# A change to a kernel

A Trainium2 kernel in raw Bass. Each change is traced through the code before it is run; then its result is given, and at the end why.

## The inputs

From the reference program:

~~~python
D_MODEL = 1024
BATCH = 1
SEQ = 512
DEPTH = 2
CHUNK = 64
N_B_LAYERS = DEPTH // 2
N_A_LAYERS = DEPTH - N_B_LAYERS
SSM_EXPAND = 2
SSM_D_INNER = SSM_EXPAND * D_MODEL
SSM_HEAD_DIM = 64
SSM_HEADS = SSM_D_INNER // SSM_HEAD_DIM
SSM_GROUPS = 8
SSM_HEADS_PER_GROUP = SSM_HEADS // SSM_GROUPS
SSM_STATE = 128
SSM_CONV = 4
SSM_CONV_DIM = SSM_D_INNER + 2 * SSM_GROUPS * SSM_STATE
SSM_IN_DIM = 2 * SSM_D_INNER + 2 * SSM_GROUPS * SSM_STATE + SSM_HEADS
SSD_CHUNK = CHUNK
DT_MIN = 0.001
DT_MAX = 0.1
DIFF_HEAD_DIM = 64
DIFF_V_DIM = 2 * DIFF_HEAD_DIM
DIFF_HEADS = D_MODEL // DIFF_V_DIM
DIFF_WIDTH = DIFF_HEADS * DIFF_V_DIM
KV_DIM = DIFF_HEADS * 2 * DIFF_HEAD_DIM + DIFF_WIDTH
Q_BLOCK = 128
ALIBI_MAX_EXP = 8.0
EPS = 1e-5
DEPTH_2 = 1
N_META = 16
D_MIX = D_MODEL
D_POOL = D_MIX // 4
POOL_WINDOWS = (2, 4, 8, 16)
POOL_GROUPS = len(POOL_WINDOWS)
POOL_GW = D_POOL // POOL_GROUPS
D_CONV = D_MIX // 4
CONV_K = 31
D_RNN = D_MIX - D_POOL - D_CONV
RG_HEADS = 8
def setup_inputs(seed=0):
    out = dict(first_inputs(seed))
    for name, value in second_inputs(seed + 1).items():
        if name != "x":
            out[name + "_2"] = value
    return out
def setup_inputs(seed=0):
    import zlib
    import numpy as np
    out = dict(_drawn_inputs(seed))
    spreads = {}
    factors = {'a_conv_b': 4.003,
     'kv_norm_g': 2.69,
     'b_norm_g': 2.713,
     'b_sub_g': 3.797,
     'convb_dw_b_2': 5.932,
     'convb_ln_g_2': 3.73,
     'convb_ln_b_2': 8.0,
     'rg_b_a_2': 62.382,
     'rg_b_x_2': 36.152}
    for name, (base, spread) in spreads.items():
        noise = np.random.default_rng([zlib.crc32(name.encode()), seed]).standard_normal(out[name].shape)
        drawn = base * np.exp(spread * noise) if base else spread * noise
        out[name] = __import__('jax').numpy.asarray(drawn.astype(out[name].dtype))
    for name, factor in factors.items():
        out[name] = (out[name] * factor).astype(out[name].dtype)
    return out
~~~

## The kernel

This version passes the check below. Parts that the changes do not touch are left out, as marked.

~~~python
import math
from contextlib import ExitStack
import concourse.bass as bass
from concourse import mybir
ALU = mybir.AluOpType
ACT = mybir.ActivationFunctionType
AX = mybir.AxisListType
F32 = mybir.dt.float32
F32R = mybir.dt.float32r
P = 128
D = 1024
KT = D // P
SEQ = 512
META = 16
T2 = SEQ + META
HALF2 = T2 // 2
NT = SEQ // P
# ... lines 18 to 24 left out
DW_K = 31
# ... lines 26 to 44 left out
C_ANORM = C_GROUP + GW * GROUPS
C_KVN = C_ANORM + 8
C_BN = C_KVN + 8
C_FIN = C_BN + 8
C_MIX = C_FIN + 8
C_MLP = C_MIX + 8
C_SUBG = C_MLP + 8
C_DTB = C_SUBG + 1
C_ALOG = C_DTB + 1
C_PSC = C_ALOG + 1
C_DWW = C_PSC + 2
C_DWB = C_DWW + 2 * DW_K
C_LNG = C_DWB + 2
C_LNB = C_LNG + 2
C_RGW = C_LNB + 2
C_RGB = C_RGW + 16
# ... lines 61 to 64 left out
K_ID = 0
K_CAUSAL = K_ID + P
# ... lines 67 to 69 left out
NCONST = K_UPPER + 1
# ... lines 71 to 90 left out
class Steps:
# ... lines 92 to 100 left out
    def mark(self, ins):
        self(ins)
        self.wait()
# ... lines 104 to 109 left out
def ds(at, n):
    return bass.ds(at, n) if not isinstance(at, int) else slice(at, at + n)
TOKENS2 = [(0, 128), (128, 128), (256, 128), (384, 128), (512, META)]
LOG1P_TERMS = 7
def build(nc, t):
    with ExitStack() as ctx:
# ... lines 116 to 126 left out
        par = sb("par", [P, NPAR])
        con = sb("con", [P, NCONST])
# ... lines 129 to 137 left out
        cst = sb("cst", [P, 3])
        stat = sb("stat", [P, 96])
        psum = ctx.enter_context(nc.psum_tensor("psum", [P, 8, 512], F32))
# ... lines 141 to 144 left out
        def place(*shape, at=None):
            at = top[0] if at is None else at
            n = math.prod(shape)
            top[0] = at + n
            assert top[0] <= ARENA, top[0]
            v = arena[:, at:at + n]
# ... lines 151 to 155 left out
        one, eps1, eps2 = cst[:, 0:1], cst[:, 1:2], cst[:, 2:3]
        ident = con[:, K_ID:K_ID + P]
        causal = con[:, K_CAUSAL:K_CAUSAL + P]
        decay_in = place(HPG, NT, P, at=0)
# ... lines 160 to 167 left out
        DTS = top[0]
# ... lines 169 to 174 left out
        tok = place(3, NT, 32)
        gsq = place(2, SEQ, at=MIX)
        yoff = place(2, SEQ - P, at=MIX)
        x_tok = place(NT, D, at=0)
        dts = [place(SEQ, at=DTS + SEQ * i) for i in range(8)]
        meta_tok = place(D, at=MIX + 4 * SEQ)
        sq = place(2, T2, at=0)
# ... lines 182 to 184 left out
        asc = place(2 * P * 10, at=0)
        awt = place(10, P)
        aq = place(2, SEQ, at=KT * T2)
# ... lines 188 to 202 left out
        rr = place(T2, at=0)
# ... lines 204 to 214 left out
        ft = place(SEQ, at=6 * T2)
        fs = place(SEQ)
        osb = place(2, D, at=0)
        gout = place(D)
        scratch = place(D)
        S = {}
        for name in (
            "par_in con_in x_in0 x_in1 x_in2 x_in3 meta_in lam_in dist_in bd_in pw_in raw0 raw1 ab_in acs_out gout_in out0 out1 "
# ... lines 223 to 229 stand in the diff
            "sq_ready ss_ready nst_ready ah_ready al_ready nsd_ready nrs_ready nrb_ready nrt_ready bh_ready bl_ready "
            "sc_ready scs_ready mx_ready ex_ready w_ready wt_tp wt_ready vt_tp vt_ready sg_ready o_ready osd_ready "
            "on_ready ont_ready og_ready oh_ready ol_ready "
            "meta_sq s2_ready r1_ready rr_ready "
            "bg_ready tap0_ready dw_ready ln_tp ln_sd ln_shift ln_ready lnb_tp cs_ready pwm_ready xc0_ready "
            "sp_done tanh_done ln_stat xc_ready rg_ready rga_ready at_ready m2_ready mu_ready scan_ready ge_ready yc_ready "
# ... lines 236 to 240 left out
        def bank(i):
            return psum[:, i, :]
# ... lines 243 to 248 left out
        def stat_at(c, n=NT, rows=P):
            return stat[0:rows, c:c + n]
# ... lines 251 to 254 left out
        LAM, SLOPE, EA, LAMS = 72, 73, 74, 94
        N_SD, N_RS, N_R2 = 76, 82, 88
        @block.sync
        def _(sp):
# ... lines 259 to 263 left out
            def group(g):
                for j, c in enumerate(ssd_cols(g)):
                    load(g * 6 + (U_MAMBA + j), t["a_w_in"], 0, c)
            sp.dma_start(con[:, :], t["consts"]).then_inc(S["con_in"], 16)
# ... lines 268 to 297 left out
            for n, c in enumerate(IN2_TILES):
# ... lines 299 to 323 left out
        def _(pool):
            pool.dma_start(par[:, :], t["params"]).then_inc(S["par_in"], 16)
            pool.dma_start(meta_tok[0:META, :], t["meta_tokens_2"]).then_inc(S["meta_in"], 16)
            pool.wait_ge(S["dt_acs"], 1)
            pool.dma_start(t["acs"], dts[6][96:128, :]).then_inc(S["acs_out"], 16)
# ... lines 329 to 335 left out
            def exponents(s):
                pool.wait_ge(S["ab_in"], (s * 16 + 16).v)
                nc.gpsimd.tensor_copy(gacs.rearrange("p (c h) -> p c h", h=HPG), tok[:, 0, :, ds((s * HPG).v, HPG)]
                                      ).then_inc(S["pool_own"], 1)
                pool.wait_ge(S["pool_own"], (s + 1).v)
                nc.gpsimd.tensor_tensor(mix, decay_in, gacs.rearrange("p (c h) -> p h c", h=HPG).unsqueeze(3)
                                        .to_broadcast([P, HPG, NT, P]), ALU.subtract).then_inc(S["seg_ready"], 1)
            def add_squares(s):
                pool.wait_ge(S["gsq_ready"], (s + 1).v)
                nc.gpsimd.tensor_tensor(gsq[:, 0, :], gsq[:, 0, :], gsq[:, 1, :], ALU.add
                                        ).then_inc(S["gadd_ready"], 1)
            spread(Lin(0))
            pool.wait_ge(S["tok_ready"], 1)
# ... lines 349 to 367 left out
        def _(pe):
            mm, tp = nc.tensor.matmul, nc.tensor.transpose
            def tile_of(u, m, xh, xl, wide, k0=0, first=True, last=True, ks=range(KT), ready=None,
# ... lines 371 to 380 left out
                for i, k in enumerate(ks):
                    if ready is not None:
                        pe.wait_ge(S[ready[0]], ready[1] + i)
                    for n, (wv, xv) in enumerate(((w_hi, xh), (w_hi, xl), (w_lo, xh))):
                        for out, c0, cn in outs:
                            ins = mm(out, wv[:, u.par, k, :], xv[:, k0 + k, c0:c0 + cn],
                                     start=(first and begin and i == 0 and n == 0),
                                     stop=(last and end and i == len(ks) - 1 and n == 2), skip_group_check=True)
                if end:
                    ins.then_inc(S["unit_done"], 1)
            def sums(out, v, tiles, ready):
                for i, (c0, cn) in enumerate(tiles):
                    ins = mm(out[0:cn, i:i + 1], v[:, c0:c0 + cn], one, start=True, stop=True,
                             skip_group_check=True)
                ins.then_inc(ready, 1)
            def spread(out, col, tiles, ready):
                for i, (c0, cn) in enumerate(tiles):
                    ins = tp(out[:, c0:c0 + cn], col[0:cn, i:i + 1].to_broadcast([cn, P]), ident[0:cn, 0:cn])
                ins.then_inc(ready, 1)
            TOKENS1 = TOKENS2[:NT]
            pe.wait_ge(S["con_in"], 16)
            for k in range(KT):
# ... lines 403 to 407 left out
                for i in range(NT):
                    ins = tp(bank(2 + k % 4)[:, P * i:P * i + P], x_tok[:, i, P * k:P * k + P], ident)
                ins.then_inc(S["x_tp"], 1)
            tile_of(Lin(U_DT), Lin(0), a_hi, a_lo, False, ready=("x_lo", 1))
            pe.wait_ge(S["meta_in"], 16)
            for k in range(KT):
                ins = tp(bank(6)[:, META * k:META * k + META], meta_tok[0:META, P * k:P * k + P],
# ... lines 415 to 421 left out
            def ssd_turn(s):
# ... lines 423 to 425 left out
                for c in range(NT):
                    for j in range(2):
                        ins = tp(bank(4 + c // 2)[:, 256 * (c % 2) + P * j:256 * (c % 2) + P * j + P],
                                 sx[:, 2 + j, P * c:P * c + P], ident)
                ins.then_inc(S["tpx_ready"], 1)
                for c in range(NT - 1):
                    tp(bank(2)[:, P * c:P * c + P], sx[:, 0, P * c:P * c + P], ident)
                for c in range(NT):
                    ins = mm(bank(3)[:, P * c:P * c + P], sx[:, 0, P * c:P * c + P], sx[:, 1, P * c:P * c + P],
                             start=True, stop=True, skip_group_check=True)
                ins.then_inc(S["cb_ready"], 1)
            def ssd_states(s):
                pe.wait_ge(S["bt_ready"], (s + 1).v)
                pe.wait_ge(S["xw_ready"], (s + 1).v)
                for c in range(NT - 1):
                    ins = mm(bank(2 + c // 2)[:, 256 * (c % 2):256 * (c % 2) + 256], b_tok[:, c, :],
                             xend[:, c, :], start=True, stop=True, skip_group_check=True)
                ins.then_inc(S["st_ready"], 1)
            def ssd_y(s):
                pe.wait_ge(S["m_ready"], (s + 1).v)
                for c in range(NT):
                    for r in range(HPG):
                        mm(bank(4 + r // 2)[64 * (r % 2):64 * (r % 2) + 64, P * c:P * c + P],
                           xdt[:, c, 64 * r:64 * r + 64], mix[:, r, c, :],
                           start=True, stop=True, skip_group_check=True)
# ... lines 451 to 453 left out
                for c in range(1, NT):
                    for j in range(2):
                        ins = mm(bank(6 + j)[:, P * c:P * c + P], state[:, c - 1, P * j:P * j + P],
                                 sx[:, 1, P * c:P * c + P], start=True, stop=True, skip_group_check=True)
# ... lines 458 to 464 left out
            def group(g):
# ... lines 466 to 469 left out
                ssd_states(s)
                tile_of(u + 2, m + 2, a_hi, a_lo, False)
                ssd_y(s)
                tile_of(u + 3, m + 3, a_hi, a_lo, False)
                tile_of(u + 4, m + 4, a_hi, a_lo, False)
                group_sums(s)
# ... lines 476 to 490 stand in the diff
                group(Lin(3, 2, i))
            def wout(j, m, k, ks=range(KT)):
                tile_of(m * 2 + (U_WOUT + j), m + (M_WOUT + j % 2), b_hi, b_lo, False, k * KT, k == 0, k == 1, ks)
            def square_sums(n, v, b=7):
                pe.wait_ge(S["ss_ready"], n)
                sums(bank(b), v, TOKENS1, S["nst_ready"])
            def wout_first(j, k, ks=range(KT)):
                u = Lin(U_WOUT + 4 * k + j)
                pe.wait_ge(S["lo_ready"], (u + 1).v)
                for n in ks:
                    for i, (wv, xv) in enumerate(((w_hi, b_hi), (w_hi, b_lo), (w_lo, b_hi))):
                        ins = mm(bank((1, 0, 2, 3)[j]), wv[:, u.par, n, :], xv[:, k * KT + n, 0:SEQ],
                                 start=(k == 0 and n == 0 and i == 0), stop=(k == 1 and n == KT - 1 and i == 2),
                                 skip_group_check=True)
# ... lines 505 to 531 left out
            def scores(s, q):
                for i in range(2):
                    ins = mm(bank(2 + 2 * (q % 2) + i)[:, 0:P * (q + 1)],
                             aq[64 * i:64 * i + 64, s.par, P * q:P * q + P],
                             ak[64 * i:64 * i + 64, s.par, 0:P * (q + 1)],
                             start=True, stop=True, skip_group_check=True)
                ins.then_inc(S["sc_ready"], 1)
            def turn_weights(b, q0, q1, s):
                pe.wait_ge(S["w_ready"], (s * NT + q1).v)
                n = 0
                for q in range(q0, q1):
                    for k in range(q + 1):
                        ins = tp(bank(b)[:, P * n:P * n + P], asc[:, P * q * (q + 1) + P * k:][:, 0:P], ident)
                        n += 1
                ins.then_inc(S["wt_tp"], 1)
            def values(s, q):
                for k in range(q + 1):
                    ins = mm(bank(7)[:, P * q:P * q + P], awt[:, q * (q + 1) // 2 + k, :], avt[:, s.par, k, :],
                             start=(k == 0), stop=(k == q), skip_group_check=True)
                return ins
            def turn_v(n):
                pe.wait_ge(S["acc_read"], (n * 4 + (M_ATT + 2)).v)
                for k in range(NT):
                    ins = tp(bank(2)[:, P * k:P * k + P], afm[:, P * k:P * k + P], ident)
                ins.then_inc(S["vt_tp"], 1)
            def turn_out(f):
                pe.wait_ge(S["on_ready"], (f + 1).v)
                for k in range(NT):
                    ins = tp(bank(3)[:, P * k:P * k + P], aon[:, P * k:P * k + P], ident)
                ins.then_inc(S["ont_ready"], 1)
            def head(n, attend=True, finish=True):
                u, m, s, f = n * 4 + U_ATT, n * 4 + M_ATT, n - 1, n - 2
                first = n.reg is None and n.c == 0
                def proj(j, ks=range(KT)):
                    tile_of(u + j, m + j, *((a_hi, a_lo) if j < 2 else (b_hi, b_lo)), False, ks=ks,
                            ready={0: ("al_ready", 1), 2: ("bl_ready", 1)}.get(j) if first else None)
# ... lines 568 to 619 left out
            def bout(p, half, j, ks=range(4)):
# ... lines 621 to 624 left out
                for k in ks:
                    x = KT + 4 * half + k
                    for n, (wv, xv) in enumerate(((w_hi, b_hi), (w_hi, b_lo), (w_lo, b_hi))):
                        ins = mm(acc(m), wv[:, u.par, 2 * k + j, :], xv[:, x, 0:SEQ],
                                 start=(k == 0 and n == 0), stop=(k == 3 and n == 2), skip_group_check=True)
# ... lines 630 to 661 left out
            for k in range(KT):
                ins = mm(bank(5)[0:META, 0:1], sqm[:, k, :], one, start=(k == 0), stop=(k == KT - 1),
                         skip_group_check=True)
# ... lines 665 to 724 left out
            for j in range(2):
                for i, (c0, cn) in enumerate(TOKENS1):
                    ins = tp(bank(4 + j)[:, c0:c0 + cn], lnt[:, i, P * j:P * j + P], ident)
# ... lines 728 to 730 left out
            for j in range(2):
                for k in range(2):
                    ins = mm(bank(6 + j), pwt[:, k, j, :], dwo[:, k, 0:SEQ],
                             start=(k == 0), stop=(k == 1), skip_group_check=True)
            ins.then_inc(S["pwm_ready"], 1)
            pe.wait_ge(S["pool_ready"], 2)
            for j in range(2):
                ins = mm(bank(4 + j), bdw[:, j, :], plp[:, j, POOL_PAD + META:POOL_PAD + T2],
                         start=True, stop=True, skip_group_check=True)
# ... lines 740 to 750 left out
            for half in range(2):
                u0, m0 = U_MLP + 32 * half, M_MLP + 24 * half
                if half == 0:
                    tile_of(Lin(u0), Lin(m0), a_hi, a_lo, False, ready=("al_ready", KT + 1))
# ... lines 755 to 772 left out
            for i in range(NT):
                if i >= 2:
                    pe.wait_ge(S["o_done"], i - 1)
                for k in range(KT):
                    ins = tp(psum[:, 4 + 2 * (i % 2) + k // 4, P * (k % 4):P * (k % 4) + P],
# ... lines 778 to 780 left out
        def _(act):
            own = Steps(act, S["act_own"])
            ac = nc.scalar.activation
            def hi(u):
# ... lines 785 to 787 left out
                ac(w_hi[:, u.par, :, :], w_raw[:, u.par, :, :], ACT.Copy).then_inc(S["hi_ready"], 1)
            def whole(u):
                act.wait_ge(S[f"raw{u.par}"], (u.half * 16 + 16).v)
                for k in range(KT):
                    ins = ac(w_raw[:, u.par, k, :], w_raw[:, u.par, k, :], ACT.Copy, scale=gfm[:, k:k + 1])
                ins.then_inc(S["hi_ready"], 1)
            def root(out, in_, eps, scale, ready):
                ac(out, in_, ACT.Sqrt, scale=scale, bias=eps[0:out.shape[0], :]).then_inc(ready, 1)
            act.wait_ge(S["par_in"], 16)
            for k in range(KT):
# ... lines 798 to 800 left out
                ins = ac(a_hi[:, k, 0:SEQ], bank(2 + k % 4), ACT.Copy,
                         scale=par[:, C_ANORM + k:C_ANORM + k + 1])
                if k % 2:
                    ins = ac(h[:, k, META:T2], bank(2 + k % 4), ACT.Copy)
                ins.then_inc(S["x_hi"], 1)
            hi(Lin(1))
            for i in range(NT):
                ins = ac(b_hi[:, 2 * i:2 * i + 2, 0:SEQ], x_tok[:, i, :].rearrange("p (a b) -> p a b", a=2), ACT.Square,
                         accum_out=stat[:, X_SUM + i:X_SUM + i + 1])
# ... lines 810 to 815 left out
            ac(rt[:, 0:SEQ], bank(7), ACT.Copy).then_inc(S["rt_ready"], 1)
            def first_tap(g, j):
# ... lines 818 to 820 left out
                ac(conv[:, j % 2, :], pre[:, 3:3 + SEQ], ACT.Identity, scale=gconv[:, 5 * j + 3:5 * j + 4],
                   bias=gconv[:, 5 * j + 4:5 * j + 5]).then_inc(S["tap_ready"], 1)
# ... lines 823 to 830 left out
            def decays(s):
                act.wait_ge(S["seg_ready"], (s + 1).v)
                ac(mix, mix, ACT.Relu, scale=-1.0).then_inc(S["relu_done"], 1)
                act.wait_ge(S["cb_ready"], (s + 1).v)
                ac(b_tok.rearrange("p c n -> p (c n)"), bank(2)[:, 0:(NT - 1) * P],
                   ACT.Copy).then_inc(S["bt_ready"], 1)
                act.wait_ge(S["relu_done"], (s + 1).v)
                ac(mix, mix, ACT.Exp, scale=-1.0).then_inc(S["mexp_ready"], 1)
                ac(stat[:, DEC:DEC + 8].rearrange("p (h c) -> p h c", h=HPG),
                   decay_in[:, :, 1:3, P - 1], ACT.Exp).then_inc(S["dec_ready"], 1)
            def token_decays(s):
                for r in range(HPG):
                    rows = slice(64 * (r % 2), 64 * (r % 2) + 64)
                    ac(edec[rows, r // 2, :].rearrange("p (c l) -> p c l", l=P), decay_in[rows, r, 1:NT, :],
                       ACT.Exp).then_inc(S["e_ready"], 1)
# ... lines 846 to 851 left out
            def output_high(s):
                act.wait_ge(S["un_ready"], (s + 1).v)
                for j in range(2):
                    ac(row(b_hi, s * 2 + j, 0, SEQ), gun[:, j, :], ACT.Copy,
                       scale=ggate[:, 2 + j:3 + j]).then_inc(S["uh_ready"], 1)
# ... lines 857 to 873 left out
                hi(u + 6)
                silu(g, 3)
                silu(g, 4)
                group_root(s)
                output_high(s)
                hi(u + 7)
                silu(g, 5)
# ... lines 881 to 893 stand in the diff
            silu(g, 2)
            hi(u + 5)
            first_tap(g, 3)
            act.wait_ge(S["dt_acs"], 2)
            ac(dts[7][96:128, :], dts[7][96:128, :], ACT.Exp).then_inc(S["dt_endexp"], 1)
            silu(g, 3)
            hi(u + 6)
# ... lines 901 to 907 stand in the diff
                group(Lin(2, 2, i))
                group(Lin(3, 2, i))
            def squares_at(m, sq, ssq):
                return ssq if m.reg is None and m.c == 0 else sq[:, m.par, :]
            def wout_tile(m, j, prep=True):
                if prep:
                    hi(m * 2 + (U_WOUT + 4 + j))
# ... lines 915 to 917 left out
                ac(row(a_hi, m, 0, SEQ), row(h, m, META, T2), ACT.Copy,
                   scale=par[:, ds((m + C_KVN).v, 1)]).then_inc(S["ah_ready"], 1)
# ... lines 920 to 938 left out
            def b_operand(ks):
                for k in ks:
                    ac(b_hi[:, k, 0:SEQ], h[:, k, META:T2], ACT.Copy,
                       scale=par[:, C_BN + k:C_BN + k + 1]).then_inc(S["bh_ready"], 1)
# ... lines 943 to 948 left out
            ac(rt[:, 0:SEQ], bank(6), ACT.Copy).then_inc(S["nrt_ready"], 1)
            b_operand(range(4, KT))
            act.wait_ge(S["lam_sum"], 1)
            ac(stat_at(LAMS, 2), stat_at(LAMS, 2), ACT.Exp).then_inc(S["lam_exp"], 1)
            own.mark(ac(spl[:, 0, :], par[:, C_LAM:C_LAM + 4], ACT.Abs))
            ac(spl[:, 0, :], spl[:, 0, :], ACT.Exp, scale=-1.0).then_inc(S["sp_exp"], 1)
            ac(sqm, h[:, :, 0:META], ACT.Square).then_inc(S["meta_sq"], 1)
            def exps(s, q):
                n = P * (q + 1)
                act.wait_ge(S["mx_ready"], (s * NT + (q + 1)).v)
                own.mark(ac(stat_at(A_NB + 2 * q, 2), stat_at(A_MX + 2 * q, 2), ACT.Copy, scale=-0.125))
                for i in range(2):
                    part = asc[:, P * q * (q + 1) + n * i:P * q * (q + 1) + n * i + n]
                    ac(part, part, ACT.Exp, bias=stat_at(A_NB + 2 * q + i, 1), scale=0.125,
                       accum_out=stat_at(A_SUM + 2 * q + i, 1)).then_inc(S["ex_ready"], 1)
            def copy_weights(b, q0, q1, s, n):
                first, last = q0 * (q0 + 1) // 2, q1 * (q1 + 1) // 2
                act.wait_ge(S["wt_tp"], (s * 3 + n).v)
                ac(awt[:, first:last, :].rearrange("p a b -> p (a b)"), bank(b)[:, 0:P * (last - first)],
                   ACT.Copy).then_inc(S["wt_ready"], 1)
            def out_high(f):
                act.wait_ge(S["og_ready"], (f + 1).v)
                ac(row(b_hi, f + KT, 0, SEQ), aog, ACT.Copy, scale=spl[:, 5, 0:1]).then_inc(S["oh_ready"], 1)
            def attention_squares(s):
# ... lines 973 to 976 left out
                own.mark(ins)
                root(stat_at(O_SD), stat_at(O_SUM), eps1, 1.0 / P, S["osd_ready"])
            def head(n, attend=True, finish=True):
# ... lines 980 to 988 left out
                ac(avt[:, n.par, :, :].rearrange("p a b -> p (a b)"), bank(2), ACT.Copy
# ... lines 990 to 1024 left out
            def bout_tile(m):
                act.wait_ge(S["acc_read"], (m + (M_BOUT + 9)).v)
                ac(row(a_hi, m, META, T2), row(h, m, META, T2), ACT.Copy,
                   scale=col(gfm, m)).then_inc(S["yh_ready"], 1)
                ac(squares_at(m, sq, ssq)[:, 0:SEQ], row(h, m, META, T2), ACT.Square).then_inc(S["act_own"], 1)
                ac(squares_at(m, sq2, ssq2)[:, 0:SEQ], row(h, m, META, T2), ACT.Square,
                   scale=par[:, ds((m + C_FIN).v, 1)]).then_inc(S["s2_ready"], 1)
# ... lines 1032 to 1038 left out
            ac(stat[0:META, N_SD + 4:N_SD + 5], bank(5)[0:META, 0:1], ACT.Sqrt, scale=1.0 / D,
               bias=eps2[0:META, :]).then_inc(S["nsd_ready"], 1)
# ... lines 1041 to 1045 left out
            ac(rr[:, META:T2], bank(4), ACT.Copy).then_inc(S["rr_ready"], 1)
            ac(rr[:, 0:META], bank(7)[:, 0:META], ACT.Copy).then_inc(S["rr_ready"], 1)
            ac(rt[:, META:T2], bank(5), ACT.Copy).then_inc(S["rr_ready"], 1)
            def gate_sigmoids(j):
# ... lines 1050 to 1052 left out
                for a, c in enumerate((C_BA, C_BX)):
                    ac(halves(rtmp[:, 4 * (j % 2) + a, :]), psum[:, 4 + 2 * a:6 + 2 * a, 0:HALF2], ACT.Sigmoid,
                       bias=par[:, c + j:c + j + 1]).then_inc(S["rga_ready"] if a else S["act_own"], 1)
                own.n += 1
            def gate_exps(js):
                own.wait()
                act.wait_ge(S["sp_done"], 1)
                for j in js:
                    r = rtmp[:, 4 * (j % 2), :]
                    own.mark(ac(rtmp[:, 4 * (j % 2) + 2, :], r, ACT.Exp, scale=rga[:, 0, j:j + 1]))
                    ac(rtmp[:, 4 * (j % 2) + 3, :], r, ACT.Tanh, scale=rga[:, 1, j:j + 1]).then_inc(S["tanh_done"], 1)
# ... lines 1064 to 1074 left out
            def rnn_high(p):
                for j in (2 * p, 2 * p + 1):
                    act.wait_ge(S["yc_ready"], j + 1)
                    ac(b_hi[:, 4 + j, 0:SEQ], xc[:, j, META:T2], ACT.Copy).then_inc(S["yh_ready"], 1)
            def first_tap_long(j):
                act.wait_ge(S["acc_read"], M_IN2 + 2 * j + 2)
                at = C_DWW + DW_K * j + DW_K - 1
                ac(dwo[:, j, :], cu[:, j, DW_K - 1 + META:DW_K - 1 + T2], ACT.Identity, scale=par[:, at:at + 1],
                   bias=par[:, C_DWB + j:C_DWB + j + 1]).then_inc(S["tap0_ready"], 1)
            def first_tap_short(j):
                act.wait_ge(S["acc_read"], M_IN2 + 5 + j)
                at = C_RGW + 4 * j + 3
                ac(xc[:, j, :], cxp[:, 3:3 + T2], ACT.Identity, scale=par[:, at:at + 1],
                   bias=par[:, C_RGB + j:C_RGB + j + 1]).then_inc(S["xc0_ready"], 1)
# ... lines 1089 to 1112 left out
            for i in range(NT):
                ins = ac(lnt[:, i, :], bank(1 + 2 * (i // 2))[:, 256 * (i % 2):256 * (i % 2) + 256],
                         ACT.Identity, scale=stat_at(N_RS + i, 1), bias=stat_at(N_R2 + i, 1))
# ... lines 1116 to 1119 left out
            for j in range(2):
                ac(dwo[:, j, 0:SEQ], bank(4 + j), ACT.Silu,
                   scale=par[:, C_LNG + j:C_LNG + j + 1],
                   bias=par[:, C_LNB + j:C_LNB + j + 1]).then_inc(S["cs_ready"], 1)
# ... lines 1124 to 1127 left out
            for j in range(2):
                ac(b_hi[:, 2 + j, 0:SEQ], bank(6 + j), ACT.Copy
                   ).then_inc(S["yh_ready"], 1)
            act.wait_ge(S["poolm_ready"], 1)
            for j in range(2):
                ac(b_hi[:, j, 0:SEQ], bank(4 + j), ACT.Copy,
                   scale=par[:, C_PSC + j:C_PSC + j + 1]).then_inc(S["yh_ready"], 1)
            rnn_high(0)
            rnn_high(1)
            def out2_tile(m):
# ... lines 1138 to 1140 left out
                ac(row(a_hi, m, 0, SEQ), row(h, m, META, T2), ACT.Copy,
                   scale=par[:, ds((m + C_MLP).v, 1)]).then_inc(S["ah_ready"], 1)
# ... lines 1143 to 1151 left out
            ac(rt[:, 0:SEQ], bank(4), ACT.Copy
# ... lines 1153 to 1171 left out
            for i in range(NT):
                act.wait_ge(S["otp_ready"], i + 1)
                own.mark(ac(scratch, psum[:, 4 + 2 * (i % 2):6 + 2 * (i % 2), :].rearrange("p a b -> p (a b)"),
# ... lines 1175 to 1177 left out
        def _(dve):
            own = Steps(dve, S["dve_own"])
            tt, ts, stt, cp = (nc.vector.tensor_tensor, nc.vector.tensor_scalar, nc.vector.scalar_tensor_tensor,
# ... lines 1181 to 1190 left out
            def log1p_start(e, w, z, z2, out):
                own.mark(ts(w, e, 2.0, None, ALU.add))
                own.mark(nc.vector.reciprocal(w, w))
                own.mark(tt(z, e, w, ALU.mult))
                own.mark(tt(z2, z, z, ALU.mult))
                own.mark(ts(out, z2, 1.0 / (2 * LOG1P_TERMS + 1), None, ALU.mult))
            def log1p_terms(z2, out, ks):
                for k in ks:
                    own.mark(stt(out, out, 1.0 / (2 * k + 1), z2, ALU.add, ALU.mult))
            def log1p_end(z, mx, out):
                own.mark(stt(out, out, 1.0, z, ALU.add, ALU.mult))
                own.mark(stt(out, out, 2.0, mx, ALU.mult, ALU.add))
            nc.vector.memset(stat[:, :], 1.0).then_inc(S["consts_set"], 1)
# ... lines 1204 to 1210 left out
            own(ts(spl[:, 5, 0:1], par[:, C_SUBG:C_SUBG + 1], 1.0 - LAMBDA_INIT, None, ALU.mult))
            for k in range(KT):
# ... lines 1213 to 1215 left out
                stt(a_lo[:, k, 0:SEQ], bank(2 + k % 4), par[:, C_ANORM + k:C_ANORM + k + 1],
# ... lines 1217 to 1222 left out
            dve.wait_ge(S["meta_tp"], 1)
            cp(h[:, :, 0:META], bank(6)[:, 0:KT * META].rearrange("p (a b) -> p a b", a=KT)
               ).then_inc(S["meta_cp"], 1)
            rows = slice(96, 128)
            d = [v[rows, :] for v in dts]
            lo(Lin(2))
            dve.wait_ge(S["rt_ready"], 1)
# ... lines 1230 to 1236 stand in the diff
                    own(cp(gconv[:, :], par[:, ds((g * GW + C_GROUP).v, 20)]))
                dve.wait_ge(S["unit_done"], (g * 6 + (U_MAMBA + j + 1)).v)
                if j < 4:
                    if g.reg is not None or g.c + j > 0:
                        dve.wait_ge(S["pre_silu"], (g * 4 + j).v)
                    tt(pre[:, 3:3 + SEQ], acc(m), rt[:, 0:SEQ], ALU.mult).then_inc(S["acc_read"], 1)
                    return
                dve.wait_ge(S["silu_done"], (n - 1).v)
                tt(conv[:, j % 2, :], acc(m), rt[:, 0:SEQ], ALU.mult).then_inc(S["acc_read"], 1)
            def taps_of(g, j):
                c = conv[:, j % 2, :]
                w = [gconv[:, 5 * j + k:5 * j + k + 1] for k in range(3)]
                dve.wait_ge(S["tap_ready"], (g * 4 + (j + 1)).v)
                own.mark(stt(c, pre[:, 2:2 + SEQ], w[2], c, ALU.mult, ALU.add))
                own.mark(stt(c, pre[:, 1:1 + SEQ], w[1], c, ALU.mult, ALU.add))
                stt(c, pre[:, 0:SEQ], w[0], c, ALU.mult, ALU.add).then_inc(S["pre_silu"], 1)
            g, u = Lin(0), Lin(U_MAMBA)
# ... lines 1254 to 1277 stand in the diff
                         ALU.subtract, ALU.mult)
            ins.then_inc(S["dt_acs"], 1)
# ... lines 1280 to 1290 stand in the diff
                    dve.wait_ge(S["ul_ready"], s.v)
                own(cp(ggate[:, :], par[:, ds((s * GW + (C_GROUP + 20)).v, 4)]))
                cp(gtok[:, :, :, :], tok[:, 1:3, :, ds((s * HPG).v, HPG)]).then_inc(S["gt_ready"], 1)
            def weigh_x(s):
                dve.wait_ge(S["gt_ready"], (s + 1).v)
                dve.wait_ge(S["tpx_ready"], (s + 1).v)
                xt = psum[:, 4:6, :].rearrange("p b (c r f) -> p (b c) r f", c=2, r=HPG)
                own(tt(xdt.rearrange("p c (r f) -> p c r f", r=HPG), xt,
                       gtok[:, 0, :, :].unsqueeze(3).to_broadcast([P, NT, HPG, 64]), ALU.mult))
                own(tt(xend.rearrange("p c (r f) -> p c r f", r=HPG), xt[:, 0:NT - 1],
                       gtok[:, 1, 0:NT - 1, :].unsqueeze(3).to_broadcast([P, NT - 1, HPG, 64]), ALU.mult))
                dve.wait_ge(S["cb_ready"], (s + 1).v)
                tt(cb, bank(3).rearrange("p (c l) -> p c l", c=NT),
                   causal.unsqueeze(1).to_broadcast([P, NT, P]), ALU.mult).then_inc(S["xw_ready"], 1)
            def weigh_pairs(s):
                dve.wait_ge(S["xw_ready"], (s + 1).v)
                dve.wait_ge(S["mexp_ready"], (s + 1).v)
                tt(mix, mix, cb.unsqueeze(1).to_broadcast([P, HPG, NT, P]), ALU.mult).then_inc(S["m_ready"], 1)
            def states(s):
                dve.wait_ge(S["st_ready"], (s + 1).v)
                dve.wait_ge(S["dec_ready"], (s + 1).v)
                own.mark(cp(state[:, 0, :], bank(2)[:, 0:256]))
                for c in (1, 2):
                    dec = stat[:, DEC + c - 1:DEC + 8:2].unsqueeze(2).to_broadcast([P, HPG, 64])
                    own.mark(tt(state[:, c, :].rearrange("p (r f) -> p r f", r=HPG),
                                state[:, c - 1, :].rearrange("p (r f) -> p r f", r=HPG), dec, ALU.mult))
                    ins = tt(state[:, c, :], state[:, c, :], bank(2 + c // 2)[:, 256 * (c % 2):256 * (c % 2) + 256],
                             ALU.add)
                    if c == 1:
                        own.mark(ins)
                    else:
                        ins.then_inc(S["s_ready"], 1)
            def output(s):
# ... lines 1324 to 1326 left out
                for j in range(2):
                    own(stt(y[:, j, :], sx[:, 2 + j, :], ggate[:, j:j + 1], bank(4 + j), ALU.mult, ALU.add))
                own.wait()
                own.mark(tt(y[:, :, P:SEQ], y[:, :, P:SEQ], yoff, ALU.add))
# ... lines 1331 to 1335 left out
            def normed(s):
                dve.wait_ge(S["grb_ready"], (s + 1).v)
                tt(gun, y, bank(7).unsqueeze(1).to_broadcast([P, 2, SEQ]), ALU.mult).then_inc(S["un_ready"], 1)
            def output_low(s):
                dve.wait_ge(S["uh_ready"], (s * 2 + 2).v)
                for j in range(2):
                    ins = stt(row(b_lo, s * 2 + j, 0, SEQ), gun[:, j, :], ggate[:, 2 + j:3 + j],
# ... lines 1343 to 1389 left out
            def add_squares(m, n, base):
# ... lines 1391 to 1395 left out
                tt(ssq[:, 0:n], ssq[:, 0:n], sq[:, m.par, 0:n], ALU.add).then_inc(S["ss_ready"], 1)
            def wout_tile(m, u, out):
                dve.wait_ge(S["unit_done"], (u + 1).v)
                tt(row(h, m, META, T2), row(h, m, META, T2), out, ALU.add).then_inc(S["acc_read"], 1)
# ... lines 1400 to 1402 left out
                stt(row(a_lo, m, 0, SEQ), row(h, m, META, T2), par[:, ds((m + C_KVN).v, 1)],
# ... lines 1404 to 1412 left out
            def b_operand(ks):
                for k in ks:
                    dve.wait_ge(S["bh_ready"], k + 1)
                    stt(b_lo[:, k, 0:SEQ], h[:, k, META:T2], par[:, C_BN + k:C_BN + k + 1],
# ... lines 1417 to 1423 left out
            own.mark(tt(lamp, lv[:, :, 0, :], lv[:, :, 1, :], ALU.mult))
            nc.vector.tensor_reduce(stat_at(LAMS, 2), lamp, AX.X, ALU.add).then_inc(S["lam_sum"], 1)
# ... lines 1426 to 1434 left out
            def biased(s, q):
                n, at = P * (q + 1), P * q * (q + 1)
                dve.wait_ge(S["sc_ready"], (s * NT + (q + 1)).v)
                for i in range(2):
                    ins = stt(asc[:, at + n * i:at + n * i + n], dist[:, SEQ - n:SEQ], stat_at(SLOPE, 1),
                              bank(2 + 2 * (q % 2) + i)[:, 0:n], ALU.mult, ALU.add)
                ins.then_inc(S["scs_ready"], 1)
                dve.wait_ge(S["scs_ready"], (s * NT + (q + 1)).v)
                nc.vector.tensor_reduce(stat_at(A_MX + 2 * q, 2), asc[:, at:at + 2 * n].rearrange(
                    "p (a b) -> p a b", a=2), AX.X, ALU.max).then_inc(S["mx_ready"], 1)
            def weigh(s, q):
                n, at = P * (q + 1), P * q * (q + 1)
# ... lines 1447 to 1450 left out
                stt(asc[:, at:at + n], asc[:, at:at + n], stat_at(A_RC + 2 * q, 1), asc[:, at + n:at + 2 * n],
                    ALU.mult, ALU.add).then_inc(S["w_ready"], 1)
# ... lines 1453 to 1460 left out
            def normed_values(s):
                dve.wait_ge(S["osd_ready"], (s + 1).v)
                own.mark(nc.vector.reciprocal(stat_at(O_RS), stat_at(O_SD)))
                tt(aon.rearrange("p (a b) -> p a b", a=NT), bank(7).rearrange("p (a b) -> p a b", a=NT),
                   stat_at(O_RS).unsqueeze(2).to_broadcast([P, NT, P]), ALU.mult).then_inc(S["on_ready"], 1)
# ... lines 1466 to 1510 left out
            ts(rga[:, 1, :], spl[:, 4, :], 8.0, None, ALU.mult).then_inc(S["sp_done"], 1)
# ... lines 1512 to 1551 left out
            def add_square_pair(m):
# ... lines 1553 to 1556 left out
                tt(ssq2[:, 0:SEQ], ssq2[:, 0:SEQ], sq2[:, m % 2, 0:SEQ], ALU.add).then_inc(S["ss_ready"], 1)
# ... lines 1558 to 1589 left out
            def long_tap():
                j, k = taps.pop(0)
                src = cu[:, j, DW_K - 1 - k + META:DW_K - 1 - k + T2]
                at = C_DWW + DW_K * j + DW_K - 1 - k
# ... lines 1594 to 1603 left out
            def short_conv(j):
                c = xc[:, j, :]
                for k in (2, 1, 0):
# ... lines 1607 to 1612 left out
                    at = C_RGW + 4 * j + k
# ... lines 1614 to 1622 left out
            def scans(j0):
# ... lines 1624 to 1633 left out
                for j in (j0, j0 + 1):
                    b = 4 * (j % 2)
                    own.upto(n + 3 + j - j0)
                    nc.vector.tensor_tensor_scan(xc[:, j, :], rtmp[:, b + 2, :], rtmp[:, b + 1, :], 0.0,
                                                 ALU.mult, ALU.add).then_inc(S["scan_ready"], 1)
# ... lines 1639 to 1675 left out
            def layer_norm_shift():
                dve.wait_ge(S["ln_sd"], 1)
                own.mark(nc.vector.reciprocal(stat_at(N_RS), stat_at(N_SD)))
                stt(stat_at(N_R2), bnag[:, :, 0], -1.0, stat_at(N_RS), ALU.mult, ALU.mult).then_inc(S["ln_shift"], 1)
# ... lines 1680 to 1744 left out
            def out2_tile(m):
# ... lines 1746 to 1749 left out
                tt(hm, hm, acc(m + M_OUT2), ALU.add).then_inc(S["acc_read"], 1)
# ... lines 1751 to 1777 left out
            def down(m, half, prep=True):
# ... lines 1779 to 1783 left out
                tt(hm, hm, acc(m + (M_MLP + 24 * half + 16)), ALU.add).then_inc(S["acc_read"], 1)
# ... lines 1785 to 1819 left out
def constants():
    import numpy as np
    con = np.zeros((P, NCONST), np.float32)
# ... lines 1823 to 1826 left out
    for t in range(2):
        for half in range(2):
            w = windows[half, t]
            rows = slice(64 * half, 64 * half + 64)
# ... lines 1831 to 1845 left out
    par = np.zeros((P, NPAR), np.float32)
# ... lines 1847 to 1856 left out
    for at, name in ((C_ANORM, "a_norm_g"), (C_KVN, "kv_norm_g"), (C_BN, "b_norm_g"), (C_FIN, "final_norm_g"),
                     (C_MIX, "mix_norm_g_2"), (C_MLP, "mlp_norm_g_2"), (C_SUBG, "b_sub_g"), (C_PSC, "pool_scale_2"),
                     (C_DWB, "convb_dw_b_2"), (C_LNG, "convb_ln_g_2"), (C_LNB, "convb_ln_b_2"),
                     (C_RGB, "rg_conv_b_2"), (C_BA, "rg_b_a_2"), (C_BX, "rg_b_x_2"), (C_LAM, "rg_lambda_2")):
# ... lines 1861 to 1869 left out
    for at, name, n in ((0, "pool_w_2", 4), (2, "rg_w_a_2", 8), (6, "rg_w_x_2", 8)):
# ... lines 1871 to 1888 left out
~~~

## The check

Each version is built for the chip and then run in the instruction-level simulator with its race detector on. The run must end, and the outputs must be finite and agree with the reference within bounds. A version can fail by a data race, a semaphore race, a deadlock, NaN or inf, wrong values, a read of memory that it has not written, or a refusal by the build. The simulator fills memory that was never written with NaN and refuses most reads of bytes that still belong to an earlier tile.

## Change 1, to the kernel above

~~~diff
--- before.py
+++ after.py
@@ -223,7 +223,7 @@
             "hi_ready lo_ready unit_done acc_read part_done "
             "act_own dve_own pool_own seg_ready relu_done "
             "consts_set x_tp x_hi x_lo x_cp meta_tp meta_cp xsum_ready xsd_ready rs_ready rb_ready rt_ready "
-            "dt_pre dt_exp dt_acs dt_endexp dt_tok dt_tp tok_ready gt_ready tap_ready "
+            "dt_pre dt_x dt_exp dt_tok dt_cum dt_acs dt_endexp dt_tp tok_ready gt_ready tap_ready "
             "pre_silu silu_done mexp_ready dec_ready e_ready tpx_ready cb_ready bt_ready xw_ready m_ready "
             "st_ready s_ready y_ready u_ready gsq_ready gadd_ready gst_ready gsd_ready grs_ready grb_ready un_ready uh_ready "
             "ul_ready "
@@ -476,15 +476,30 @@
                 tile_of(u + 5, m + 5, a_hi, a_lo, False, ks=range(6))
                 group_spread(s)
                 tile_of(u + 5, m + 5, a_hi, a_lo, False, ks=range(6, KT))
-            for j in range(1, 6):
+            def first_group(j):
                 tile_of(Lin(U_MAMBA + j), Lin(M_MAMBA + j), a_hi, a_lo, False)
+            def turn_steps(v, at, ready=None):
+                for c in range(NT):
+                    ins = tp(bank(6)[:, at + 32 * c:at + 32 * c + 32], v[96:128, P * c:P * c + P],
+                             con[96:128, K_ID + 96:K_ID + 128])
+                if ready:
+                    ins.then_inc(S[ready], 1)
+            first_group(1)
+            pe.wait_ge(S["dt_pre"], 1)
+            pe.wait_ge(S["meta_cp"], 1)
+            turn_steps(dts[0], 0, "dt_x")
+            first_group(2)
+            first_group(3)
             pe.wait_ge(S["dt_tok"], 1)
-            pe.wait_ge(S["meta_cp"], 1)
-            for n, v in enumerate((dts[6], dts[5], dts[7])):
-                for c in range(NT):
-                    ins = tp(bank(6)[:, P * n + 32 * c:P * n + 32 * c + 32], v[96:128, P * c:P * c + P],
-                             con[96:128, K_ID + 96:K_ID + 128])
-            ins.then_inc(S["dt_tp"], 1)
+            for c in range(NT):
+                ins = mm(bank(7)[96:128, P * c:P * c + P], tok[:, 1, c, :], causal, start=True, stop=True,
+                         skip_group_check=True)
+            ins.then_inc(S["dt_cum"], 1)
+            first_group(4)
+            first_group(5)
+            pe.wait_ge(S["dt_endexp"], 1)
+            turn_steps(dts[6], 0)
+            turn_steps(dts[7], P, "dt_tp")
             group(Lin(1))
             with pe.Fori(0, 3) as i:
                 group(Lin(2, 2, i))
@@ -881,13 +896,13 @@
             g, u = Lin(0), Lin(U_MAMBA)
             hi(u + 2)
             first_tap(g, 0)
-            act.wait_ge(S["dt_pre"], 1)
-            own.mark(ac(dts[1][96:128, :], dts[0][96:128, :], ACT.Abs, bias=par[96:128, C_DTB:C_DTB + 1]))
-            ac(dts[1][96:128, :], dts[1][96:128, :], ACT.Exp, scale=-1.0).then_inc(S["dt_exp"], 1)
-            ac(stat[96:128, EA:EA + 1], par[96:128, C_ALOG:C_ALOG + 1], ACT.Exp).then_inc(S["dt_exp"], 1)
             silu(g, 0)
             hi(u + 3)
             first_tap(g, 1)
+            act.wait_ge(S["dt_x"], 1)
+            own.mark(ac(dts[1][:, 0:P], bank(6)[:, 0:P], ACT.Abs))
+            ac(dts[1][:, 0:P], dts[1][:, 0:P], ACT.Exp, scale=-1.0).then_inc(S["dt_exp"], 1)
+            ac(stat[96:128, EA:EA + 1], par[96:128, C_ALOG:C_ALOG + 1], ACT.Exp).then_inc(S["dt_exp"], 1)
             silu(g, 1)
             hi(u + 4)
             first_tap(g, 2)
@@ -901,7 +916,7 @@
             silu(g, 4)
             hi(u + 7)
             act.wait_ge(S["dt_tp"], 1)
-            ac(tok.rearrange("p a b c -> p (a b c)"), bank(6)[:, 0:3 * P], ACT.Copy).then_inc(S["tok_ready"], 1)
+            ac(tok[:, 0, :, :].rearrange("p b c -> p (b c)"), bank(6)[:, 0:P], ACT.Copy).then_inc(S["tok_ready"], 1)
             silu(g, 5)
             group(Lin(1))
             with act.Fori(0, 3) as i:
@@ -1230,7 +1245,7 @@
             dve.wait_ge(S["unit_done"], 1)
             tt(d[0], psum[rows, 0, :], rt[rows, 0:SEQ], ALU.mult).then_inc(S["acc_read"], 1)
             dve.wait_ge(S["acc_read"], 1)
-            ts(d[2], d[0], par[rows, C_DTB:C_DTB + 1], 0.0, ALU.add, ALU.max).then_inc(S["dt_pre"], 1)
+            ts(d[0], d[0], par[rows, C_DTB:C_DTB + 1], None, ALU.add).then_inc(S["dt_pre"], 1)
             def evacuate_in(g, j):
                 n, m = g * 6 + j, g * 6 + (M_MAMBA + j)
                 if j == 0:
@@ -1254,24 +1269,25 @@
             evacuate_in(g, 0)
             lo(u + 2)
             taps_of(g, 0)
-            dve.wait_ge(S["dt_exp"], 2)
-            log1p_start(d[1], d[3], d[3], d[4], d[5])
             evacuate_in(g, 1)
             lo(u + 3)
+            e, pos, z, z2 = (dts[i][:, 0:P] for i in (1, 2, 3, 4))
+            step = tok[:, 1, :, :].rearrange("p b c -> p (b c)")
+            dve.wait_ge(S["dt_x"], 1)
+            own(ts(pos, bank(6)[:, 0:P], 0.0, None, ALU.max))
             taps_of(g, 1)
-            log1p_terms(d[4], d[5], range(LOG1P_TERMS - 1, 3, -1))
+            dve.wait_ge(S["dt_exp"], 2)
+            log1p_start(e, z, z, z2, step)
             evacuate_in(g, 2)
             lo(u + 4)
+            log1p_terms(z2, step, range(LOG1P_TERMS - 1, 0, -1))
+            own.mark(stt(step, step, 1.0, z, ALU.add, ALU.mult))
+            stt(step, step, 2.0, pos, ALU.mult, ALU.add).then_inc(S["dt_tok"], 1)
             taps_of(g, 2)
-            log1p_terms(d[4], d[5], range(3, 0, -1))
-            log1p_end(d[3], d[2], d[5])
             evacuate_in(g, 3)
             lo(u + 5)
-            own.mark(ts(d[0], d[5], stat[rows, EA:EA + 1], -1.0, ALU.mult, ALU.mult))
-            for c in range(NT):
-                ins = nc.vector.tensor_tensor_scan(d[6][:, P * c:P * c + P], cst[rows, 0:1].to_broadcast([32, P]),
-                                                   d[0][:, P * c:P * c + P], 0.0, ALU.mult, ALU.add)
-            ins.then_inc(S["dt_acs"], 1)
+            dve.wait_ge(S["dt_cum"], 1)
+            ts(d[6], bank(7)[rows, :], stat[rows, EA:EA + 1], -1.0, ALU.mult, ALU.mult).then_inc(S["dt_acs"], 1)
             dve.wait_ge(S["dt_acs"], 1)
             for c in range(NT):
                 ins = ts(d[7][:, P * c:P * c + P], d[6][:, P * c:P * c + P], d[6][:, P * c + P - 1:P * c + P], -1.0,
@@ -1280,11 +1296,12 @@
             taps_of(g, 3)
             evacuate_in(g, 4)
             lo(u + 6)
-            dve.wait_ge(S["dt_endexp"], 1)
-            tt(d[7], d[7], d[5], ALU.mult).then_inc(S["dt_tok"], 1)
             evacuate_in(g, 5)
             lo(u + 7)
-            dve.wait_ge(S["tok_ready"], 1)
+            dve.wait_ge(S["dt_tp"], 1)
+            tt(tok[:, 2, :, :].rearrange("p b c -> p (b c)"), bank(6)[:, P:2 * P], step, ALU.mult
+               ).then_inc(S["dt_tok"], 1)
+            dve.wait_ge(S["dt_tok"], 2)
             dve.wait_ge(S["acs_out"], 16)
             def group_columns(s):
                 if s.reg is not None or s.c > 0:
~~~

### Trace

1. Hunks in order.
 - Names: `dt_x` and `dt_cum` are new, and the other `dt_` names are reordered.
 - PE: `turn_steps` transposes `dts[0]` into bank 6 columns 0:128. A matmul of `tok[:, 1]` with `causal` goes to bank 7, partitions 96:128. `dts[6]` and `dts[7]` are turned later into bank 6 columns 0:256.
 - ACT: Abs/Exp now work on `dts[1][:, 0:P]` with 128 partitions, after `dt_x`. The final copy fills `tok[:, 0]` only.
 - DVE: the bias add is in place in `d[0]`. The softplus series is token-major, its result in `tok[:, 1]`. The scan is replaced by a read of bank 7. `tok[:, 2]` is a product from bank 6.
 - DVE waits: `dt_endexp` and `tok_ready` are removed, and `dt_x`, `dt_tp`, `dt_tok` 2 and `dt_cum` are added.

2. Is the arithmetic the same? `d[0]` = x + bias on heads 96:128. Chunk c turns [32,128] into [128,32], at columns 32c, so four chunks fill 0:128, which matches `tok`'s (NT, 32). ACT gives exp(-|x|), and `pos` is max(x,0). `log1p_start` is called with w and z both `z`, as before. The terms run k = 6 down to 1, the same six as the old ranges 6..4 and 3..1. The last two `stt` lines are `log1p_end` written out. The result is softplus.

3. Does the matmul replace the scan? out[h,l] = sum over t of step[t,h]*causal[t,l]. `cb` has B tokens on rows (lhsT is `sx[:, 0]`) and C tokens on columns and is multiplied by the same `causal`, so the mask keeps t <= l. Each c has its own start=True and its own 128 columns, so the sum restarts per chunk, as the four scans did. A later first_mm clears bits, not data, so the finished columns stay. Multiplying by `EA` and -1 afterwards is the same because `EA` is constant per head. `EA` is ready at `dt_exp` 2, which DVE waits for. The values agree.

4. Are the operands legal? K=128, M=32, N=128, output at partition 96, one bank. The Trainium skill's TensorE page permits output column starts 0/32/64/96. DVE reads PSUM rows 96:128 with a scalar on rows 96:128. The product of bank 6 and `step` has a single PSUM input. PSUM writes come from PE only. Nothing here is refused by those rules.

5. Does bank 6 still hold the meta transposes? PE waits `meta_cp` 1 before the first `turn_steps`, so DVE's read is over. For the second use PE waits `dt_endexp`. ACT reached that after its marked Abs and after `dt_acs` 2, while DVE's `pos` read, counted by `own(...)`, is waited on by the next `own.mark` long before `dt_acs`. Both old reads are closed.

6. Is bank 7 free? ACT's `rt` copy read it; DVE waited `rt_ready` 1 and later gives `dt_tok` 1, which PE waits for. After `dt_cum`, DVE reads bank 7 and increments `dt_acs` to 1, then waits for 1 before the second increment. ACT's `dt_endexp` follows `dt_acs` 2 and PE waits for it before group 1. Which banks `acc` takes is left out. `U_DT` lands in bank 0.

7. Can the new order block? First trip: PE finishes unit j=1 and needs only `dt_pre` and `meta_cp`, both given earlier by DVE. DVE passes `evacuate_in(g, 1)`, `lo(u + 3)` and `dt_x`, then `taps_of(g, 1)`, which needs ACT's `first_tap(g, 1)`, placed before ACT's own `dt_x` wait. ACT then gives `dt_exp` 2.
 Middle: PE needs weights u+2 and u+3 for `first_group(2)` and `(3)`; both `lo` calls precede the series. DVE needs only unit j=2 for `evacuate_in(g, 2)`, then `hi(u + 4)`, which follows `silu(g, 1)`. `dt_tok` reaches 1, PE gives `dt_cum`. DVE gets there past `evacuate_in(g, 3)`, whose unit is issued before PE's wait, and past `hi(u + 5)`, issued before ACT's `dt_acs` 2 wait.
 Last: `first_group(4)` and `(5)` use `lo(u + 4)` and `lo(u + 5)`, both earlier. `dt_endexp` is given, `dt_tp` follows, then DVE raises `dt_tok` to 2. No cycle appears.

8. Do semaphores mix increments? `dt_tok` comes from DVE only, and its second increment is behind `dt_tp`, so PE's wait for 1 is met by the first alone. `dt_x` and `dt_cum` have one increment each. `dt_exp` has two from ACT and is awaited at 2.

9. Same-engine hazards: DVE's late read of `step` is after `dt_cum`, which follows PE's wait on DVE's own `dt_tok` 1, so the write has completed. `gtok` reads `tok[:, 1:3]` after `dt_tok` 2. `tok[:, 0]` is read by Pool after `tok_ready`. The dropped `tok_ready` wait on DVE covered slices that DVE now writes itself. The dropped `dt_endexp` wait is covered by `dt_tp`, since PE waited for it.

10. Who owned partitions 0:96 of `dts[1..4]`? Any full-height buffer alive there would already have met rows 96:128. `meta_tok` occupies only rows 0:16 and may alias `dts`. PE read it before the `dt_x` transposes, and the PSUM page states matmuls complete in program order, so `dt_x` covers ACT and DVE. `tok[:, 1]` is written earlier than before; the places between `DTS` and `tok` are left out, so an alias with `dts` cannot be tested, and none is shown.

11. Do two engines meet in bank 6? After `dt_x`, ACT reads columns 0:128 for Abs while DVE reads the same for `pos`. After `dt_tp`, ACT reads 0:128 and DVE 128:256. Nothing orders either pair. The PSUM page says read against read in one bank and quadrant collides on silicon. In program terms DVE stands behind `lo(u + 3)` or `lo(u + 7)`, each after the matching `hi`, while ACT has only `first_tap` or nothing in between, so the reads tend to fall apart in time, though no wait enforces it. As memory accesses these are two reads, which change no bytes. This stays an open risk of B.

12. Later writers: ACT's `tok[:, 0]` read of bank 6 precedes its Relu and Exp for group 1. These lead to `mexp_ready`, `m_ready` and PE's next bank 6 writes. The `acs` DMA out of `dts[6]` is covered by `acs_out` 16 on DVE.

13. Weighing: values, progress, counts and all write orders close. The riskiest new access is the PE write of bank 7 rows 96:128, closed by `pe.wait_ge(S["dt_tok"], 1)` before it and by `dve.wait_ge(S["dt_cum"], 1)` after it. The shared reads of bank 6 remain the one possible fault, dependent on read pairs being reported. The forecast is a pass.

Verdict before the run: it passes the check (chance of passing: 69 in 100).

### Result

The version failed with a data race.

~~~text
PsumBankConflict: PSUM bank conflict (core 0): DVE READ(psum) and the earlier Activation READ(psum) both use PSUM bank 6, partitions 0-31, and nothing orders them: the earlier instruction is Activation instruction #27 and engine DVE is only synchronized with Activation instructions through #25.
Prior Instruction I-4184 : ACT Activation wait:S[dt_x]>=1 out=[dt.float32@arena_set+9219:[[14248, 128], [1, 128]]] in=[dt.float32@psum_set+3072:[[4096, 128], [1, 128]], 0, 1, 0] func=ActivationFunctionType.Abs  update:S[act_own]++1
Current Instruction I-5573 : DVE TensorScalarPtr wait:S[dt_x]>=1 out=[dt.float32@arena_set+9731:[[14248, 128], [1, 128]]] in=[dt.float32@psum_set+3072:[[4096, 128], [1, 128]], 0] op0=AluOpType.max reverse0=False op1=AluOpType.bypass reverse1=False apply_transpose=False is_tensor_scalar_addr=False is_scalar_tensor_tensor=False is_tensor_tensor_scan=False negate_second_output=False  update:S[dve_own]++1
~~~

## Trying a fix

Step 11 found it: ACT's Abs (I-4184) and DVE's `pos` maximum (I-5573) both read bank 6 behind `dt_x` alone, so DVE knows Activation only through #25, not #27. The `tok[:, 0]` copy and the `tok[:, 2]` product repeat the slip behind `dt_tp`. Each pair needs a wait.

~~~diff
--- before.py
+++ after.py
@@ -1275,7 +1275,7 @@
             step = tok[:, 1, :, :].rearrange("p b c -> p (b c)")
             dve.wait_ge(S["dt_x"], 1)
-            own(ts(pos, bank(6)[:, 0:P], 0.0, None, ALU.max))
             taps_of(g, 1)
             dve.wait_ge(S["dt_exp"], 2)
+            own(ts(pos, bank(6)[:, 0:P], 0.0, None, ALU.max))
             log1p_start(e, z, z, z2, step)
             evacuate_in(g, 2)
@@ -1300,4 +1300,5 @@
             lo(u + 7)
             dve.wait_ge(S["dt_tp"], 1)
+            dve.wait_ge(S["tok_ready"], 1)
             tt(tok[:, 2, :, :].rearrange("p b c -> p (b c)"), bank(6)[:, P:2 * P], step, ALU.mult
                ).then_inc(S["dt_tok"], 1)
~~~

`dt_exp` 2 includes the Exp that waited for the marked Abs, so `pos` reads bank 6 after it; the next `own.mark` still covers `pos`. `tok_ready` 1 puts the product after ACT's copy, and ACT needs nothing DVE gives later: `evacuate_in(g, 5)` and `lo(u + 7)` come before the wait. No count or space changes. The remaining risk is a fault that the early stop hid, such as an alias of the full-height `dts` slices in left-out lines. Chance of passing: 84 in 100.

The patched version passed the check.

The run confirms that with both waits the check reports no conflict; the patched version was not run on a chip. It cures the reported pair, giving up the overlap of DVE's `pos` read with ACT's Abs, and of the product with the `tok[:, 0]` copy. The `tok_ready` wait was not tested alone, so its need is unproven by a run. The kept `dt_x` wait on DVE is now implied by `dt_exp` 2.

## Why change 1 failed

The rule comes from the PSUM page of the Trainium skill and from the message: two different engines may not access one bank and quadrant at the same time, read against read included.

Before the change these lines were safe because Abs and the `max` worked on `dts` in SBUF. ACT's `tok` copy was the reader of bank 6 after `dt_tp`, and DVE went on only after `tok_ready` 1.

A chip would be harmed if the reads overlap: the skill page reports `PSUM_COLLISION`, status 1004, and wrong data for colliding reads.

The trace in hindsight. Step 11 found both pairs and wrote "Nothing orders either pair", then discounted them with "the reads tend to fall apart in time" and "two reads, which change no bytes". Neither is an ordering. The skill page it cited counts ScalarE-read with VectorE-read as a collision, and the result reports the bank conflict as a data race. Step 13 should therefore have forecast a failure: in the failing version DVE waits for `dt_exp` only after `pos`.

Step 9 is incomplete: it accounts for the dropped `tok_ready` wait only by the slices that DVE now writes. That wait also put DVE's later work behind ACT's read of bank 6, and its removal left the second pair open. The progress and semaphore counts in steps 7 and 8 agree with the patched version, which passes with one read moved and one wait added.

To carry over. When a change lets two different engines access the same PSUM bank and quadrant, whatever releases them, look for a chain of waits that orders the two accesses, directly or through another engine; different columns or the absence of a write does not excuse them.
